# A change to a kernel

A Trainium2 kernel in raw Bass. Each change is traced through the code before it is run; then its result is given, and at the end why.

## The inputs

From the reference program:

~~~python
D_MODEL = 1024
BATCH = 1
SEQ = 256
DEPTH = 1
D_RNN = 1024
RNN_BLOCKS = 8
RNN_BW = D_RNN // RNN_BLOCKS
CONV_W = 4
LRU_C = 8.0
N_HEADS = 8
HEAD_DIM = 128
D_ATTN = N_HEADS * HEAD_DIM
MOBA_BLOCK = 256
MOBA_TOPK = 3
Q_CHUNK = 32
N_BRANCH = 2
D_FF = 2816
FFN_CONV_W = 3
D_IN = 2 * D_RNN + 3 * D_ATTN + N_BRANCH * D_MODEL
EPS = 1e-6
NEG = -1e30
ROPE_THETA = 10000.0
BLOCK = 128
HEAD_DIM_2 = 64
SWA_HEADS = 8
SWA_KV_HEADS = 2
SWA_GROUP = SWA_HEADS // SWA_KV_HEADS
WINDOW = 128
MLA_HEADS = 8
MLA_NOPE_DIM = 64
MLA_ROPE_DIM = 32
MLA_V_DIM = 64
MLA_QK_DIM = MLA_NOPE_DIM + MLA_ROPE_DIM
Q_LORA_RANK = 384
KV_LORA_RANK = 256
D_FF_2 = -(-8 * D_MODEL // (3 * 256)) * 256
IN_SIZES = [
    SWA_HEADS * HEAD_DIM_2,
    SWA_KV_HEADS * HEAD_DIM_2,
    SWA_KV_HEADS * HEAD_DIM_2,
    Q_LORA_RANK,
    KV_LORA_RANK,
    MLA_ROPE_DIM,
    D_MODEL,
    D_MODEL,
]
IN_WIDTH = int(sum(IN_SIZES))
IN_OFFSETS = [int(v) for v in np.cumsum(IN_SIZES)[:-1]]
def setup_inputs(seed=0):
    out = dict(first_inputs(seed))
    for name, value in second_inputs(seed + 1).items():
        if name != "x":
            out[name + "_2"] = value
    return out
def setup_inputs(seed=0):
    import zlib
    import numpy as np
    out = dict(_drawn_inputs(seed))
    spreads = {}
    factors = {'norm1_g': 6.286,
     'conv_b': 3.466,
     'b_r': 8.0,
     'b_i': 8.0,
     'q_norm_g': 8.0,
     'k_norm_g': 8.0,
     'norm2_g': 3.353,
     'ffn_conv_b': 8.0,
     'mix_norm_g_2': 8.0,
     'swa_sinks_2': 165.083,
     'q_norm_g_2': 8.0,
     'kv_norm_g_2': 8.0,
     'ffn_norm_g_2': 13.455,
     'final_norm_g_2': 23.969}
    for name, (base, spread) in spreads.items():
        noise = np.random.default_rng([zlib.crc32(name.encode()), seed]).standard_normal(out[name].shape)
        drawn = base * np.exp(spread * noise) if base else spread * noise
        out[name] = __import__('jax').numpy.asarray(drawn.astype(out[name].dtype))
    for name, factor in factors.items():
        out[name] = (out[name] * factor).astype(out[name].dtype)
    return out
~~~

## The kernel

This version passes the check below. Parts that the changes do not touch are left out, as marked.

~~~python
import numpy as np
import concourse.bass as bass
from concourse import mybir
from contextlib import ExitStack
P = 128
SEQ = 256
HALVES = SEQ // P
D = 1024
KD = D // P
FF = 2816
FT = FF // P
HEADS = 8
SLAB = 2048
WIDE = SLAB // KD
RING = 3
EPS = 1e-6
NEG = -1e30
KW = 4
FKW = 3
D_IN2 = 3488
SEQ_COLS = 1440
QLAT, KVLAT = 384, 256
OFF_KA, OFF_VA, OFF_QL, OFF_KVL, OFF_KR = 512, 640, 768, 1152, 1408
MLA_D, NOPE, ROPE, VD = 96, 64, 32, 64
PARAMS = ("norm1_g", "conv_w", "conv_b", "b_r", "b_i", "lru_lambda", "norm2_g", "mix_norm_g_2", "ffn_norm_g_2",
          "q_norm_g_2", "kv_norm_g_2", "q_norm_g", "k_norm_g", "ffn_conv_w", "ffn_conv_b")
PCOLS = (KD, KW * KD, KD, KD, KD, KD, KD, KD, KD, QLAT // P, KVLAT // P, 1, 1, FKW * FT, FT)
# ... lines 28 to 48 left out
SLABS = len(PLAN)
STEPS = FF // WIDE
S_XR, S_G, S_RI, S_Q, S_K, S_V, S_GATE, S_PR, S_PA, S_OUT = 0, 4, 8, 9, 13, 17, 21, 29, 33, 37
S_RNN = S_Q + 1
S2_SEQ, S2_GA, S2_UQ, S2_UKV, S2_GB = FFN1 + 33, FFN1 + 39, FFN1 + 43, FFN1 + 45, FFN1 + 46
S2_OSWA, S2_OMLA, S2_OUT = FFN1 + 50, FFN1 + 52, FFN1 + 54
def strip_width(s):
    return SEQ_COLS - 4 * WIDE if S2_GA - 2 <= s < S2_GA else 2 * WIDE
def strip_of(s):
    if S_Q <= s < S_GATE:
        return (s - S_Q) // 2
    if S2_SEQ <= s < S2_GA:
        return (s - S2_SEQ) // 2
    return None
# ... lines 63 to 81 left out
GROUPS = group_plan()
GROUP_OF = {(s, i): g for g, (s, i, _) in enumerate(GROUPS)}
def bank_plan():
    banks, last, before = [], {}, []
# ... lines 86 to 98 left out
BANK, BEFORE = bank_plan()
def emptied(g):
    who = GROUPS[g][2]
    return who, sum(1 for x in GROUPS[:g + 1] if x[2] == who)
LAG_S, LAG_E, LAG_N, LAG_PT, LAG_PV = 1, 2, 3, 4, 5
def steps_at(s):
    if S_GATE <= s < S_PR + LAG_PV:
        return [s - S_GATE]
    if S2_GA <= s <= S2_OMLA:
        first = sum(STEPS_AT[:s - S2_GA])
        return [100 + first + i for i in range(STEPS_AT[s - S2_GA])]
    return []
STEPS_AT = [0, 2, 2, 1, 1, 1, 1, 2, 2, 2, 2, 2, 2, 1]
def early_att(s):
    return S_GATE < s < S_PA or S2_GA < s < S2_OUT
def late_cut(s):
    return S2_UQ <= s <= S2_UKV
def gate_of(s):
    if S2_GA <= s < S2_UQ:
        return s - S2_GA
    if S2_GB <= s < S2_OSWA:
        return s - S2_GB + S2_UQ - S2_GA
    return None
def unit_of(step):
    if 0 <= step < HEADS:
        return step
    if 100 <= step < 100 + 2 * HEADS:
        return step - 100 + HEADS
    return None
def program(nc, t):
    f32, f32r = mybir.dt.float32, mybir.dt.float32r
    ALU, ACT, AX = mybir.AluOpType, mybir.ActivationFunctionType, mybir.AxisListType.X
    with ExitStack() as ctx:
        def sb(name, shape, dt=f32):
            return ctx.enter_context(nc.sbuf_tensor(name, shape, dt))
        def sem(name):
            return ctx.enter_context(nc.semaphore(name))
# ... lines 136 to 138 left out
        pairs = [(sb(f"ahi{i}", [P, KD, SEQ], f32r), sb(f"alo{i}", [P, KD, SEQ], f32r)) for i in range(2)]
        ACT2 = sb("ahilo2", [P, KD, 2 * SEQ], f32r)
        pairs.append((ACT2[:, :, 0:SEQ], ACT2[:, :, SEQ:2 * SEQ]))
        X = sb("x_res", [P, KD, SEQ])
        XA = sb("xa", [P, SLAB])
        GG = sb("gg", [P, SLAB])
        VV = sb("vv", [P, SLAB])
        T0 = sb("gate0", [P, KD, SEQ])
        T1 = sb("gate1", [P, KD, SEQ])
        QK = sb("qk", [P, 2 * SLAB])
# ... lines 149 to 186 left out
        SQ = VV[:, :].rearrange("p (k n) -> p k n", k=KD)
# ... lines 188 to 197 left out
        def kv_parts(bank, h, c):
            src = bank[:, :].rearrange("p (n d) -> p n d", n=4)
            return ((kf[:, h, 4 * c:4 * c + 4, 0:NOPE], src[:, :, 0:NOPE]),
                    (vb[:, h, 4 * VD * c:4 * VD * c + 4 * VD].rearrange("p (n d) -> p n d", n=4), src[:, :, NOPE:P]))
# ... lines 202 to 216 left out
        pp = [ctx.enter_context(nc.psum_tensor(f"pp{i}", [P, 2, 512], f32)) for i in range(4)]
        ps = [pp[i // 2][:, i % 2, :] for i in range(8)]
        UP, GATE = pp[3], pp[0]
        def strip_banks(strip):
            return (ps[6], ps[7]) if strip % 2 == 0 else (ps[4], ps[5])
        PST, PSS, PSPT, PSPV, PSA, PSB = ps[2], (ps[3], ps[7]), (ps[4], ps[6]), ps[5], ps[6], ps[7]
        def sums_banks(n):
            return {0: (PSA, PSB), 2: (ps[2], ps[3])}.get(n, (ps[3], None))
# ... lines 225 to 245 left out
        aT, aTe, aS, aM, aE, aN, aPT, aPTe, aPV, aH, aL = (sem(n) for n in (
            "att_T", "att_T_out", "att_S", "att_max", "att_exp", "att_norm", "att_PT", "att_PT_out",
            "att_PV", "yb_hi", "yb_lo"))
# ... lines 249 to 258 left out
        POOL_MERGES = 2
        CQ_ROUND = ((0, 1), (2, 3), (4,))
# ... lines 261 to 274 left out
        def x_value(n, c):
            if n == 0:
                return in_x[c // 4], 16
            if n == 2:
                return x_ready, c // 2 + 1
            return bank_free["dve"], emptied(GROUP_OF[((S_OUT if n == 1 else S2_OUT) + c // 2, 0)])[1]
        def raw_value(s):
            return 32 * (s // RING + 1)
# ... lines 283 to 285 left out
            def halves(slot, src_of, view):
                for a in range(2):
                    e.dma_start(view[64 * a:64 * a + 64], src_of(a)).then_inc(raw_in[slot], 16)
# ... lines 289 to 320 left out
            def load_cols(s, slot, name, j, free=True):
                if free:
                    e.wait_ge(lo_ready, s - RING + 1)
                src = t[name][0].rearrange("(k a p) n -> a p k n", a=2, p=64)
                view = raw[slot][:, :].rearrange("p (k n) -> p k n", k=KD)
                halves(slot, lambda a: src[a][:, :, bass.ts(j, WIDE)], view)
            def load_down(s, slot, name, j):
                e.wait_ge(lo_ready, s - RING + 1)
                src = t[name][0].rearrange("(j k a p) n -> a p j k n", k=2, a=2, p=64)
                view = raw[slot][:, :].rearrange("p (k n) -> p k n", k=2)
                halves(slot, lambda a: src[a][:, j], view)
            def ffn(base, up, gate, down, then=None):
                load_cols(base, base % RING, up, 0)
                load_cols(base + 1, (base + 1) % RING, gate, 0)
                if then:
                    then()
                with e.Fori(1, STEPS) as j:
                    s = j * 3 + (base - 1)
                    load_cols(s, (base + 2) % RING, up, j)
                    load_cols(s + 1, base % RING, gate, j)
                    load_down(s + 2, (base + 1) % RING, down, j - 1)
                load_down(base + 3 * STEPS - 1, (base + 3 * STEPS - 1) % RING, down, STEPS - 1)
# ... lines 343 to 358 left out
            def gains():
                e.wait_ge(m_lo, 2 * (4 - POOL_MERGES))
                e.wait_ge(m_lo_pool, 2 * POOL_MERGES)
                e.dma_start(fing, t["final_norm_g"].rearrange("(a n) -> a n", a=1).to_broadcast([P, D])).then_inc(
                    in_fing, 16)
# ... lines 364 to 370 left out
        def _(e):
            count = [0]
            def link(ins):
                count[0] += 1
                ins.then_inc(act_step, 1)
                e.wait_ge(act_step, count[0])
            def hi(slot, raw_v, used):
                e.wait_ge(raw_in[slot], raw_v)
                if used:
                    e.wait_ge(*used)
                e.activation(whi[slot][:, :], raw[slot][:, :], ACT.Copy).then_inc(hi_ready, 1)
            def pre(s):
                if s < SLABS:
                    hi(s % RING, raw_value(s), used_value(s - RING) if s >= RING else None)
            def free_bank(ins):
                ins.then_inc(bank_free["act"], 1)
            def norm_hi(n, gains, h_dst, chunks):
                for c in chunks:
                    e.wait_ge(*x_value(n, c))
                    e.activation(h_dst[:, c, :], X[:, c, :], ACT.Copy, scale=gains[:, c:c + 1]).then_inc(h_hi, 1)
            def squares(n, i):
                e.activation(SQ[:, 2 * i:2 * i + 2, :], X[:, 2 * i:2 * i + 2, :], ACT.Square).then_inc(sq_ready, 1)
            def roots(n, seq):
                e.wait_ge(ssum, n + 1)
                if seq:
                    e.activation(root2[:, :], sums_banks(n)[1][:, 0:2], ACT.Sqrt, bias=epst[:, :], scale=1.0 / D).then_inc(rms_root2, 1)
                e.activation(root[:, :], sums_banks(n)[0][:, 0:SEQ], ACT.Sqrt, bias=epst[:, :], scale=1.0 / D).then_inc(rms_root, 1)
            def att(step):
                kind_base = 0 if step < 100 else 100
                u = unit_of(step)
                if u is not None and not (8 <= u < 16 and u % 2):
                    n_t = t_count(u)
                    b = tbuf(u)
                    e.wait_ge(aT, n_t)
                    if n_t > 2:
                        e.wait_ge(aS, last_reader_of_tbuf(u))
                    d = MLA_D if u >= 16 else P
                    if u < 8:
                        e.activation(qT[:, b, :], PST[:, 0:SEQ], ACT.Copy)
                        e.activation(kT[:, b, :], PST[:, SEQ:2 * SEQ], ACT.Copy, scale=qkg[:, :]).then_inc(aTe, 1)
                    else:
                        e.activation(qkT[0:d, b, :, :], PST[0:d, :].rearrange("p (i n) -> p i n", i=2),
                                     ACT.Copy).then_inc(aTe, 1)
                u = unit_of(step - LAG_PT) if step - LAG_PT >= kind_base else None
                if u is not None:
                    e.wait_ge(aPT, u + 1)
                    if u >= 2:
                        e.wait_ge(aPV, u - 1)
                    e.activation(pT[:, u % 2, :], PSPT[u % 2][:, 0:3 * P], ACT.Copy).then_inc(aPTe, 1)
                u = unit_of(step - LAG_PV) if step - LAG_PV >= kind_base else None
                if u is not None:
                    e.wait_ge(aPV, u + 1)
                    rows, chunk = yb_place(u)
                    e.activation(pairs[2][0][rows, chunk, :], PSPV[rows, 0:SEQ], ACT.Copy).then_inc(aH, 1)
                u = unit_of(step - LAG_E) if step - LAG_E >= kind_base else None
                if u is not None:
                    e.wait_ge(aM, u + 1)
                    if u >= 3:
                        e.wait_ge(aPT, u - 2)
                    for h in range(HALVES):
                        cols = slice(0, P) if h == 0 else slice(P, 3 * P)
                        if u < 8:
                            scale = cq[:, 0, h, u:u + 1]
                        else:
                            scale = (64 ** -0.5) if u < 16 else MLA_D ** -0.5
                        ins = e.activation(pr[:, u % 3, cols], sm[:, u % 2, cols], ACT.Exp,
                                           bias=nb[:, u % 3, h:h + 1], scale=scale,
                                           accum_out=sums[:, u % 3, h:h + 1])
                    if 8 <= u < 16:
                        hd = swa_head(u)
                        ins = e.activation(esink[:, u % 3, :], nb[:, u % 3, :], ACT.Exp,
                                           bias=sinks[:, 0, hd:hd + 1])
                    ins.then_inc(aE, 1)
# ... lines 444 to 455 left out
            def xa_parts(s):
                e.wait_ge(xa_ready, s + 1)
                e.activation(pairs[1][0][:, 2 * s:2 * s + 2, :], xa[:, 2 * s:2 * s + 2, :], ACT.Copy).then_inc(xa_hi, 1)
            for s in range(S_XR, S_G):
                if s == S_XR:
# ... lines 461 to 491 left out
            def decays(chunks):
                for m in chunks:
                    e.activation(decay[:, m, :], T0[:, m, :], ACT.Exp, scale=sp[:, 2, m:m + 1], bias=sp[:, 2, m:m + 1])
                    e.activation(T0[:, m, :], T0[:, m, :], ACT.Tanh, scale=sp[:, 7, m:m + 1],
                                 bias=sp[:, 7, m:m + 1]).then_inc(t_ready, 1)
            def evac_strip(s, dst, col):
                g = GROUP_OF[(s, 0)]
                width = strip_width(s)
                e.wait_ge(group_done, g + 1)
                for h, bank in enumerate(strip_banks(strip_of(s))):
                    free_bank(e.activation(dst[:, h, col:col + width], bank[:, 0:width], ACT.Copy,
                                           scale=rstd_sq[:, h:h + 1]))
                e.wait_ge(bank_free["act"], emptied(g)[1])
            def rnn_chunk(m):
                if m >= 2:
                    e.wait_ge(ya_ready, m - 1)
                e.activation(rnn_sq[:, m % 2, :], T0[:, m, :], ACT.Sqrt).then_inc(sqt_ready, 1)
            def head_squares(s, dst, col):
                if strip_of(s):
                    e.wait_ge(head_sums, strip_of(s))
                for h in range(HALVES):
                    ins = e.activation(sq_heads[:, h, :], dst[:, h, col:col + 512], ACT.Square)
                ins.then_inc(head_sq, 1)
# ... lines 515 to 537 left out
            def gate_tile(i):
                return (T0 if i < 4 else T1)[:, 2 * (i % 4):2 * (i % 4) + 2, :]
            def merge_parts(first, n0):
                def run(i):
                    e.wait_ge(merged, n0 + i + 1)
                    e.activation(pairs[0][0][:, 2 * i:2 * i + 2, :], T0[:, 2 * i:2 * i + 2, :],
                                 ACT.Copy).then_inc(m_hi, 1)
                return run
            e.wait_ge(ya_lo, KD)
            mp = merge_parts(S_PA, 0)
            for s in range(S_GATE, FFN1):
                for step in steps_at(s):
                    att(step)
                if early_att(s):
                    pre(s + 2)
                last = s in (S_OUT - 1, FFN1 - 1)
                if not last and not early_att(s + 1):
                    pre(s + 3)
                if S_PA <= s < S_OUT:
                    mp(s - S_PA)
                if s >= S_OUT:
                    i = s - S_OUT
                    norm_hi(1, pcol[:, G2:G2 + KD], pairs[2][0], (2 * i, 2 * i + 1))
                    squares(1, i)
                if last:
# ... lines 563 to 567 left out
            def ffn(which, base, n0, func):
                g_up = GROUP_OF[(base, 0)]
                free0 = emptied(g_up)[1]
                def cross(j, i, dst, banks):
                    e.wait_ge(group_done, j * 2 + (g_up + i + 1))
                    e.activation(dst, banks[:, :, SEQ:2 * SEQ], ACT.Copy).then_inc(f_cross, 1)
                def post(j, pre_a, pre_b, pre_c, last=False):
                    cross(j, 0, upn[:, :, FKW - 1:] if which == 1 else cv, UP)
                    pre_a()
                    cross(j, 1, gt, GATE)
                    if not last:
                        pre_b()
                    if which == 1:
# ... lines 581 to 584 left out
                    e.activation(buf, buf, func).then_inc(f_glu, 1)
                    if not last:
                        pre_c()
                    e.wait_ge(f_act, j + (n0 + 1))
                    if not last and not (isinstance(j, int) and j == 0):
                        e.wait_ge(down_used, j + n0 // STEPS * (STEPS - 1))
                    e.activation(act_parts[last][0], actf, ACT.Copy).then_inc(f_hi, 1)
# ... lines 592 to 596 left out
                def hi_at(j, off):
                    used = (down_used, j + n0 // STEPS * (STEPS - 1)) if off == 4 else (group_done, j * 2 + (g_up + off - 1))
                    hi((base + off) % RING, j * 32 + 32 * ((base + off) // RING + 1), used)
# ... lines 600 to 603 left out
            ffn(1, FFN1, 0, ACT.Gelu_apprx_tanh)
            norm_hi(2, pcol[:, MIXG:MIXG + KD], pairs[0][0], range(KD))
            for i in range(4):
                squares(2, i)
# ... lines 608 to 624 left out
            def cq_parts(r):
                e.wait_ge(cq_T, r + 1)
                for c in CQ_ROUND[r]:
                    e.activation(pairs[1][0][:, c, :], (PSA, PSPT[0], PSA)[r][:, SEQ * (c % 2):SEQ * (c % 2) + SEQ],
                                 ACT.Copy, scale=pcol[:, QLG + c:QLG + c + 1]).then_inc(cq_hi, 1)
            for s in range(S2_GA, FFN2):
                steps = steps_at(s)
                for step in steps[:1]:
                    att(step)
                if early_att(s) and not late_cut(s):
                    pre(s + 2)
                for step in steps[1:]:
                    att(step)
                if s == S2_GA + 1:
                    cq_parts(0)
# ... lines 640 to 663 left out
                if s >= S2_OUT:
                    i = s - S2_OUT
                    norm_hi(3, pcol[:, FFNG:FFNG + KD], pairs[2][0], (2 * i, 2 * i + 1))
                    squares(3, i)
                if last:
                    pre(s + 3)
                if gate_of(s - 1) is not None:
                    i = gate_of(s - 1)
                    e.wait_ge(bank_free["dve"], emptied(GROUP_OF[(s - 1, 0)])[1])
# ... lines 673 to 676 left out
                for c in range(2):
                    ins = e.activation(VV[:, 0:512], ps[2 + 2 * h + c][:, :], ACT.Square,
                                       accum_out=fin[:, 2 * h + c:2 * h + c + 1])
                    link(ins)
                link(e.activation(fin2[:, h:h + 1], fin[:, 2 * h:2 * h + 1], ACT.Identity,
                                  bias=fin[:, 2 * h + 1:2 * h + 2]))
                e.activation(fin2[:, 2 + h:3 + h], fin2[:, h:h + 1], ACT.Sqrt, bias=epst[:, :],
                             scale=1.0 / D).then_inc(fin_root, 1)
        @block.vector
        def _(e):
            count = [0]
            def link(ins):
                count[0] += 1
                ins.then_inc(dve_step, 1)
                e.wait_ge(dve_step, count[0])
            def lo(s, slot):
                e.wait_ge(hi_ready, s + 1)
                e.tensor_tensor(wlo[slot][:, :], raw[slot][:, :], whi[slot][:, :].bitcast(f32),
                                ALU.subtract).then_inc(lo_ready, 1)
            def pre(s):
                if s < SLABS:
                    lo(s, s % RING)
            def bc2(ap, n):
                return ap.unsqueeze(1).to_broadcast([P, n, SEQ])
            def norm_lo(n, gains, lo_dst, hi_src, chunks):
                for c in chunks:
                    e.wait_ge(*x_value(n, c))
                    e.wait_ge(h_hi, KD * n + c + 1)
                    e.scalar_tensor_tensor(lo_dst[:, c, :], X[:, c, :], gains[:, c:c + 1],
                                           hi_src[:, c, :].bitcast(f32), ALU.mult, ALU.subtract).then_inc(h_lo, 1)
            def inv(n, seq):
                if seq:
                    e.wait_ge(rms_root2, n // 2 + 1)
                    e.reciprocal(rstd_sq[:, :], root2[:, :]).then_inc(rstd2_ready, 1)
                e.wait_ge(rms_root, n + 1)
                e.reciprocal(rstd_bc[:, :], root[:, :]).then_inc(rstd_ready, 1)
                e.wait_ge(rstd_ready, n + 1)
            def normed(g, dst):
                e.wait_ge(group_done, g + 1)
                e.tensor_tensor(dst, ps[BANK[g]][:, :].rearrange("p (m n) -> p m n", m=2), bc2(rstd_bc[:, :], 2),
                                ALU.mult).then_inc(bank_free["dve"], 1)
            def att(step):
                kind_base = 0 if step < 100 else 100
                u, un, ul = (unit_of(step - lag) if step - lag >= kind_base else None
                             for lag in (LAG_S, LAG_N, LAG_PV))
                if un is not None:
                    e.wait_ge(aE, un + 1)
                    if 8 <= un < 16:
                        link(e.tensor_tensor(sums[:, un % 3, :], sums[:, un % 3, :], esink[:, un % 3, :], ALU.add))
                    link(e.reciprocal(rinv[:, un % 2, :], sums[:, un % 3, :]))
                    e.tensor_scalar(pr[:, un % 3, 0:P], pr[:, un % 3, 0:P], rinv[:, un % 2, 0:1], None, ALU.mult)
                    e.tensor_scalar(pr[:, un % 3, P:3 * P], pr[:, un % 3, P:3 * P], rinv[:, un % 2, 1:2], None,
                                    ALU.mult).then_inc(aN, 1)
                if u is not None:
                    e.wait_ge(aS, u + 1)
                    if u >= 2:
                        e.wait_ge(aE, u - 1)
                    link(e.tensor_tensor(sm[:, u % 2, :], PSS[u % 2][:, 0:3 * P],
                                         masks[:, 1 if 8 <= u < 16 else 0, :], ALU.add))
                    e.reduce_max(mx[:, u % 2, 0:1], sm[:, u % 2, 0:P], AX)
                    link(e.reduce_max(mx[:, u % 2, 1:2], sm[:, u % 2, P:3 * P], AX))
                    if u < 8:
                        e.tensor_tensor(nb[:, u % 3, :], mx[:, u % 2, :], cq[:, 1, :, u], ALU.mult).then_inc(aM, 1)
                    elif u < 16:
                        hd = swa_head(u)
                        e.tensor_scalar(nb[:, u % 3, :], mx[:, u % 2, :], -(64 ** -0.5), sinks[:, 1, hd:hd + 1],
                                        ALU.mult, ALU.min).then_inc(aM, 1)
                    else:
                        e.tensor_scalar(nb[:, u % 3, :], mx[:, u % 2, :], -(MLA_D ** -0.5), None,
                                        ALU.mult).then_inc(aM, 1)
                if ul is not None:
                    e.wait_ge(aH, ul + 1)
                    rows, chunk = yb_place(ul)
                    e.tensor_tensor(pairs[2][1][rows, chunk, :], PSPV[rows, 0:SEQ],
                                    pairs[2][0][rows, chunk, :].bitcast(f32), ALU.subtract).then_inc(aL, 1)
            e.memset(epst[:, :], EPS)
            for b in range(2):
                e.memset(xrp[:, b, :, 0:KW - 1], 0.0)
            e.memset(ones[:, :], 1.0).then_inc(consts, 1)
            e.wait_ge(in_par, 16)
            for half, cut, done in ((0, first_hi, first_lo), (1, hi_ready, lo_ready)):
                cols = slice(SLAB // 2 * half, SLAB // 2 * (half + 1))
                e.wait_ge(cut, 1)
                e.tensor_tensor(wlo[0][:, cols], raw[0][:, cols], whi[0][:, cols].bitcast(f32),
                                ALU.subtract).then_inc(done, 1)
                norm_lo(0, pcol[:, G1:G1 + KD], pairs[0][1], pairs[0][0], range(4 * half, 4 * half + 4))
            e.tensor_scalar(halfb[:, :], pcol[:, BR:BR + 16], 0.5, None, ALU.mult)
            e.tensor_tensor(qkg[:, :], pcol[:, QG:QG + 1], pcol[:, KG:KG + 1], ALU.mult)
            link(e.tensor_scalar(sp[:, 2, :], pcol[:, LAM:LAM + KD], -1.0, None, ALU.mult))
            link(e.tensor_tensor(sp[:, 0, :], sp[:, 2, :], pcol[:, LAM:LAM + KD], ALU.max))
            e.tensor_scalar(sp[:, 3, :], sp[:, 2, :], 0.0, None, ALU.max).then_inc(sp_in, 1)
            pre(1)
            pre(2)
            inv(0, True)
            def taps(s):
                e.wait_ge(tap0, s + 1)
                for k in range(1, KW):
                    for m in range(2):
                        c = 2 * s + m
                        w = CONVW + KD * k + c
                        if k > 1:
                            e.wait_ge(dve_step, count[0] - 1)
                        ins = e.scalar_tensor_tensor(xa[:, c, :], xrp[:, s % 2, m, k:k + SEQ], pcol[:, w:w + 1],
                                                     xa[:, c, :], ALU.mult, ALU.add)
                        if (k, m) != (KW - 1, 1):
                            count[0] += 1
                            ins.then_inc(dve_step, 1)
                ins.then_inc(xa_ready, 1)
            for s in range(S_XR, S_G):
                if s >= 2:
                    e.wait_ge(xa_ready, s - 1)
                normed(GROUP_OF[(s, 0)], xrp[:, s % 2, :, KW - 1:])
                if s:
                    taps(s - 1)
                pre(s + 3)
            for s in range(S_G, S_RI):
                i = s - S_G
                normed(GROUP_OF[(s, 0)], gg[:, 2 * i:2 * i + 2, :])
                if i == 0:
                    taps(S_G - 1)
# ... lines 797 to 827 left out
            for s in range(S_Q, S_GATE):
                if s != S_V:
                    pre(s + 3)
                    if 0 <= s - S_RNN < KD:
                        rnn_chunk(s - S_RNN)
                if s <= S_V and s > S_Q and (s - S_Q) % 2 == 0:
                    strip = strip_of(s - 1)
                    e.wait_ge(head_sq, strip + 1)
# ... lines 836 to 840 left out
                if s == S_V + 1:
                    e.wait_ge(sink_T, 1)
                    link(e.tensor_copy(sinks[:, 0, :], PST[:, 8:8 + HEADS]))
                    e.tensor_scalar(sinks[:, 1, :], sinks[:, 0, :], -1.0, None, ALU.mult).then_inc(sink_ready, 1)
                    e.wait_ge(qk_ss, 1)
# ... lines 846 to 848 left out
                    for h in range(HALVES):
                        kk = k_s[:, h, :].rearrange("p (n d) -> p n d", n=HEADS)
                        ins = e.tensor_tensor(kk, kk, ssqk[:, 1, h, :].unsqueeze(2).to_broadcast([P, HEADS, P]),
                                              ALU.mult)
                    ins.then_inc(qk_scaled, 1)
            def gate_tile(i):
                return (T0 if i < 4 else T1)[:, 2 * (i % 4):2 * (i % 4) + 2, :]
            def gate(s, i):
                normed(GROUP_OF[(s, 0)], gate_tile(i))
            def branch(g, tiles, dst):
                e.wait_ge(group_done, g + 1)
                e.scalar_tensor_tensor(dst[:, tiles, :], dst[:, tiles, :], 1.0,
                                       ps[BANK[g]][:, :].rearrange("p (m n) -> p m n", m=2),
                                       ALU.add, ALU.mult).then_inc(bank_free["dve"], 1)
                e.wait_ge(bank_free["dve"], emptied(g)[1])
            def nothing():
                pass
            def merge(i, n0, cut):
                tiles = slice(2 * i, 2 * i + 2)
                e.tensor_tensor(T0[:, tiles, :], T0[:, tiles, :], T1[:, tiles, :], ALU.add).then_inc(merged, 1)
                cut()
                if i >= POOL_MERGES:
                    e.wait_ge(m_hi, n0 + i + 1)
                    e.tensor_tensor(pairs[0][1][:, tiles, :], T0[:, tiles, :], pairs[0][0][:, tiles, :].bitcast(f32),
                                    ALU.subtract).then_inc(m_lo, 1)
            def residual(s, i):
                g = GROUP_OF[(s, 0)]
                e.wait_ge(group_done, g + 1)
                e.scalar_tensor_tensor(X[:, 2 * i:2 * i + 2, :], ps[BANK[g]][:, :].rearrange("p (m n) -> p m n", m=2),
                                       0.5, X[:, 2 * i:2 * i + 2, :], ALU.mult, ALU.add).then_inc(bank_free["dve"], 1)
            for s in range(S_GATE, FFN1):
                for step in steps_at(s):
                    att(step)
                if early_att(s):
                    pre(s + 2)
# ... lines 884 to 896 left out
                if S_OUT <= s < FFN1:
                    i = s - S_OUT
                    residual(s, i)
                    cut()
                    norm_lo(1, pcol[:, G2:G2 + KD], pairs[2][1], pairs[2][0], (2 * i, 2 * i + 1))
                if s < S_PA:
                    cut()
                if last:
                    pre(s + 3)
            def ffn(which, base, n0, n):
# ... lines 907 to 911 left out
                LINKS = 6 if which == 1 else 1
                state = [0]
                def both_parts(dst, banks, j, i):
                    e.wait_ge(f_cross, j * 2 + (2 * n0 + i + 1))
                    return e.tensor_tensor(dst, banks[:, :, 0:SEQ], dst, ALU.add)
                def llink(j, ins):
                    state[0] += 1
                    ins.then_inc(chain, 1)
                    e.wait_ge(chain, j * LINKS + state[0])
                def post(j, pre_a, pre_b, pre_c, last=False):
# ... lines 922 to 925 left out
                    llink(j, e.tensor_tensor(dst, dst, bc2(rstd_bc[:, :], 2), ALU.mult))
                    if not last:
                        pre_a()
                    if which == 1:
                        for m in range(2):
                            def col(k):
                                c = j * 2 + (k * FT + m)
                                return fcol[:, bass.ds(c, 1)]
# ... lines 934 to 950 left out
                    e.tensor_tensor(actf, cv, gt, ALU.mult).then_inc(f_act, 1)
                    if not last:
                        pre_c()
                    e.wait_ge(f_hi, j + (n0 + 1))
                    e.tensor_tensor(act_parts[last][1], actf, act_parts[last][0].bitcast(f32), ALU.subtract).then_inc(f_lo, 1)
                    if last:
                        pre_b()
# ... lines 958 to 968 left out
            for b in range(4):
# ... lines 970 to 972 left out
                if b:
                    norm_lo(2, pcol[:, MIXG:MIXG + KD], pairs[0][1], pairs[0][0], (2 * b - 2, 2 * b - 1))
            norm_lo(2, pcol[:, MIXG:MIXG + KD], pairs[0][1], pairs[0][0], (6, 7))
            pre(S2_SEQ + 1)
            pre(S2_SEQ + 2)
            def rope_queries(a):
                if a == 0:
                    e.wait_ge(in_misc, 16 * 7)
                    e.wait_ge(bank_free["act"], U2_FREE[1])
                src = u2[:, :, 256 * a:256 * a + 256].rearrange("p h (n d) -> p h n d", n=4)
                dst = q_r[:, :, :].rearrange("p h (n b d) -> p h b n d", b=2, d=64)[:, :, a]
                x1, x2 = src[:, :, :, 0:32], src[:, :, :, 32:64]
                cos, sin = (ropeA[:, c, :, :].unsqueeze(2).to_broadcast([P, HALVES, 4, 32]) for c in range(2))
                t0, t1, t2, t3 = (rope_t[:, i, :].rearrange("p (h n d) -> p h n d", h=HALVES, n=4) for i in range(4))
                if a:
                    e.wait_ge(rope_q, a)
                e.tensor_tensor(t0, x1, cos, ALU.mult)
                e.tensor_tensor(t1, x2, sin, ALU.mult)
                e.tensor_tensor(t2, x2, cos, ALU.mult)
                link(e.tensor_tensor(t3, x1, sin, ALU.mult))
                e.tensor_tensor(dst[:, :, :, 0:32], t0, t1, ALU.subtract)
                e.tensor_tensor(dst[:, :, :, 32:64], t2, t3, ALU.add).then_inc(rope_q, 1)
            for s in range(S2_SEQ, S2_GA):
                pre(s + 3)
                if s == S2_SEQ + 1:
                    inv(2, True)
                if S2_SEQ + 2 <= s < S2_SEQ + 4:
                    rope_queries(s - S2_SEQ - 2)
            e.wait_ge(cq_ss, 1)
            e.reciprocal(ss2[:, :, :], r2[:, :, :]).then_inc(cq_r, 1)
            e.wait_ge(cq_r, 1)
            for h in range(HALVES):
                for i, off, width in ((0, OFF_QL, QLAT), (1, OFF_KVL, KVLAT)):
                    ins = e.tensor_scalar(u2[:, h, off:off + width], u2[:, h, off:off + width], ss2[:, i, h:h + 1],
                                          None, ALU.mult)
            ins.then_inc(cq_s, 1)
            def cq_parts(r):
                e.wait_ge(cq_hi, (2, 4, 5)[r])
                for c in CQ_ROUND[r]:
                    e.scalar_tensor_tensor(pairs[1][1][:, c, :],
                                           (PSA, PSPT[0], PSA)[r][:, SEQ * (c % 2):SEQ * (c % 2) + SEQ],
                                           pcol[:, QLG + c:QLG + c + 1],
                                           pairs[1][0][:, c, :].bitcast(f32), ALU.mult,
                                           ALU.subtract).then_inc(cq_lo, 1)
            def kv_evac(i):
                g = GROUP_OF[(S2_UKV, i)]
                e.wait_ge(group_done, g + 1)
                for dst, src in kv_parts(ps[BANK[g]], i // 2, 0):
                    ins = e.tensor_copy(dst, src)
                ins.then_inc(bank_free["dve"], 1)
            for s in range(S2_GA, FFN2):
                steps = steps_at(s)
                if s == S2_UKV:
                    kv_evac(0)
                for step in steps[:1]:
                    att(step)
                if early_att(s) and not late_cut(s) and s < S2_OUT - 1:
                    pre(s + 2)
                for step in steps[1:]:
                    att(step)
                if S2_OSWA <= s < S2_OMLA:
                    e.wait_ge(gate_t, 12)
                    c = 4 * (s - S2_OSWA)
                    branch(GROUP_OF[(s, 0)], slice(c, c + 2), T0)
                if s == S2_GA + 1:
                    cq_parts(0)
                    cq_parts(1)
                if s == S2_GA + 2:
                    cq_parts(2)
                if gate_of(s) is not None:
                    gate(s, gate_of(s))
                if s == S2_UKV:
                    kv_evac(2)
                if S2_UQ <= s <= S2_UKV:
                    pre(s + 2)
                if S2_OSWA <= s < S2_OMLA:
                    c = 4 * (s - S2_OSWA) + 2
                    branch(GROUP_OF[(s, 1)], slice(c, c + 2), T0)
                if S2_OMLA <= s < S2_OUT:
                    e.wait_ge(gate_t, 16)
                    for i in range(2):
                        c = 2 * (s - S2_OMLA) + i
                        branch(GROUP_OF[(s, i)], slice(2 * c, 2 * c + 2), T1)
                        merge(c, 4, (lambda: pre(s + 2)) if s == S2_OUT - 1 and i == 0 else nothing)
                if S2_OUT <= s < FFN2:
                    i = s - S2_OUT
                    residual(s, i)
                    if s < FFN2 - 1:
                        pre(s + 3)
                    norm_lo(3, pcol[:, FFNG:FFNG + KD], pairs[2][1], pairs[2][0], (2 * i, 2 * i + 1))
                if s in (S2_OUT - 1, FFN2 - 1):
                    pre(s + 3)
            ffn(2, FFN2, STEPS, 3)
            e.wait_ge(in_fing, 16)
            for h in range(HALVES):
                e.wait_ge(fin_root, h + 1)
                link(e.reciprocal(finr[:, h:h + 1], fin2[:, 2 + h:3 + h]))
                for c in range(2):
                    cols = slice(512 * c, 512 * c + 512)
                    e.scalar_tensor_tensor(outp[:, h, cols], ps[2 + 2 * h + c][:, :], finr[:, h:h + 1],
                                           fing[:, cols], ALU.mult, ALU.mult).then_inc(y_ready, 1)
        @block.gpsimd
        def _(e):
            def fold(n):
                for i in range(1, 4):
                    e.wait_ge(sq_ready, 4 * n + i + 1)
                    if i > 1:
                        e.wait_ge(folded, 3 * n + i - 1)
                    e.tensor_tensor(SQ[:, 0:2, :], SQ[:, 0:2, :], SQ[:, 2 * i:2 * i + 2, :], ALU.add).then_inc(folded, 1)
                e.wait_ge(folded, 3 * n + 3)
                e.tensor_tensor(SQ[:, 0, :], SQ[:, 0, :], SQ[:, 1, :], ALU.add).then_inc(sq_fold, 1)
            fold(0)
            for s in range(S_XR, S_G):
                e.wait_ge(xa_hi, s + 1)
                e.tensor_tensor(pairs[1][1][:, 2 * s:2 * s + 2, :], xa[:, 2 * s:2 * s + 2, :],
                                pairs[1][0][:, 2 * s:2 * s + 2, :].bitcast(f32), ALU.subtract).then_inc(xa_lo, 1)
            e.wait_ge(group_done, GROUP_OF[(S_RI, 7)] + 1)
            for m in range(KD):
                ya = rnn_t[:, 2 + m % 2, :]
                e.wait_ge(ya_ready, m + 1)
                e.tensor_copy(pairs[1][0][:, m, :], ya).then_inc(ya_hi, 1)
                e.wait_ge(ya_hi, m + 1)
                e.tensor_tensor(pairs[1][1][:, m, :], ya, pairs[1][0][:, m, :].bitcast(f32),
                                ALU.subtract).then_inc(ya_lo, 1)
            def merge_parts(n0):
                for i in range(POOL_MERGES):
                    tiles = slice(2 * i, 2 * i + 2)
                    e.wait_ge(m_hi, n0 + i + 1)
                    e.tensor_tensor(pairs[0][1][:, tiles, :], T0[:, tiles, :], pairs[0][0][:, tiles, :].bitcast(f32),
                                    ALU.subtract).then_inc(m_lo_pool, 1)
            merge_parts(0)
            fold(1)
            fold(2)
            steps = [0]
            def link(ins):
                steps[0] += 1
                ins.then_inc(pool_step, 1)
                e.wait_ge(pool_step, steps[0])
            def rotate(src1, src2, dst1, dst2, cos, sin, n, w, done=None):
                def t3(i):
                    return rope_p[:, i, 0:n * w].rearrange("p (n w) -> p n w", n=n)
# ... lines 1114 to 1118 left out
                link(e.tensor_tensor(t3(3), src1, s_, ALU.mult))
                link(e.tensor_tensor(dst1, t3(0), t3(1), ALU.subtract))
                ins = e.tensor_tensor(dst2, t3(2), t3(3), ALU.add)
                if done:
# ... lines 1123 to 1134 left out
            for h in range(HALVES):
# ... lines 1136 to 1139 left out
                ins = e.tensor_copy(kf[:, h, :, NOPE:MLA_D],
                                    krr[:, h, :].unsqueeze(1).to_broadcast([P, HEADS, ROPE]))
            ins.then_inc(rope_k, 1)
            for i in range(2):
                for h in range(HALVES):
                    e.wait_ge(bank_free["act"], emptied(GROUP_OF[(S2_UQ + i, h)])[1])
                    src = qb[:, h, 4 * i:4 * i + 4]
                    rotate(src[:, :, 64:80], src[:, :, 80:96], src[:, :, 64:80], src[:, :, 80:96],
                           ropeB[:, 0, h, :], ropeB[:, 1, h, :], 4, 16, mla_ready if i and h else None)
            merge_parts(4)
            fold(3)
        @block.tensor
        def _(e):
            def three(out, lhs, rhs, first, last):
                e.matmul(out, lhs[0], rhs[0], start=first, stop=False, skip_group_check=True)
                e.matmul(out, lhs[0], rhs[1], start=False, stop=False, skip_group_check=True)
                return e.matmul(out, lhs[1], rhs[0], start=False, stop=last, skip_group_check=True)
            def bank_ready(g):
                s, i = GROUPS[g][:2]
                if s in (S2_GA, S2_GA + 1):
                    e.wait_ge(bank_free["dve"], emptied(GROUP_OF[(FFN1, 2 * STEPS - 1)])[1])
                elif BANK[g] < 2 and g >= 2:
                    who, n = emptied(BEFORE[g])
                    e.wait_ge(bank_free[who], n)
                elif s == S_RI and i >= 4:
                    e.wait_ge(bank_free["act"], emptied(GROUP_OF[(S_RI, i - 4)])[1])
                elif s == S2_OSWA + 1:
# ... lines 1167 to 1169 left out
            def weights(slot, k, cols, width):
                return tuple(w[slot][:, width * k:width * (k + 1)][:, cols] for w in (whi, wlo))
            def always(k):
                pass
            def feature_tiles(out, slot, kk, width, act, tiles, k0=0, ready=always):
                for k in range(kk):
                    ready(k)
                    for n, (c, o) in enumerate(tiles):
                        ins = three(out[:, o:o + SEQ], weights(slot, k, slice(c, c + P), width),
                                    (act[0][:, k0 + k, :], act[1][:, k0 + k, :]), n == 0 and k == 0, k == kk - 1)
                return ins
            def feature_pairs(out, slot, ready):
                for k in range(KD):
                    ready(k)
                    w = [weights(slot, k, slice(P * m, P * m + P), WIDE) for m in range(2)]
                    for m in range(2):
                        e.matmul(out[:, m, :], w[m][0], ACT2[:, k, :], start=k == 0, stop=False, skip_group_check=True)
                    for m in range(2):
                        ins = e.matmul(out[:, m, 0:SEQ], w[m][1], ACT2[:, k, 0:SEQ], start=False, stop=k == KD - 1,
                                       skip_group_check=True)
                return ins
            def positions(out, slot, kk, width, act, cols, halves_, k0=0, ready=always):
                for k in range(kk):
                    ready(k)
                    for n, (h, o) in enumerate(halves_):
                        ins = three(out[:, o:o + cols.stop - cols.start],
                                    tuple(a[:, k0 + k, P * h:P * h + P] for a in act),
                                    weights(slot, k, cols, width), n == 0 and k == 0, k == kk - 1)
                return ins
            def strips(s, act, ready):
                strip, half = strip_of(s), PLAN[s][2][1]
                width = strip_width(s)
                if half == 0 and strip >= 2:
                    e.wait_ge(bank_free["act"], emptied(GROUP_OF[(s - 3, 0)])[1])
                for k in range(4):
                    ready(4 * half + k)
                    for h, out in enumerate(strip_banks(strip)):
                        ins = three(out[:, 0:width], tuple(a[:, 4 * half + k, P * h:P * h + P] for a in act),
                                    weights(s % RING, k, slice(0, width), width), k == 0 and half == 0,
                                    k == 3 and half == 1)
                ins.then_inc(group_done, 1)
            def sums(n, seq):
                e.wait_ge(sq_fold, n + 1)
                e.wait_ge(consts, 1)
                if seq:
                    for h in range(HALVES):
                        e.matmul(sums_banks(n)[1][:, h:h + 1], SQ[:, 0, P * h:P * h + P], ones[:, 0:1], start=True, stop=True,
                                 skip_group_check=True)
                e.matmul(sums_banks(n)[0][:, 0:SEQ], ones[:, :], SQ[:, 0, :], start=True, stop=True).then_inc(ssum, 1)
            def att(step):
                kind_base = 0 if step < 100 else 100
                u = unit_of(step)
# ... lines 1222 to 1274 left out
                if u is not None:
                    e.wait_ge(aPTe, u + 1)
                    if u >= 1:
                        e.wait_ge(aL, u)
                    if u < 8:
                        v = [v_s[:, h, P * u:P * u + P] for h in range(2)]
# ... lines 1281 to 1289 left out
            def merge_ready(block, k):
                i = k // 2
                if i < POOL_MERGES:
                    e.wait_ge(m_lo_pool, POOL_MERGES * block + i + 1)
                else:
                    e.wait_ge(m_lo, (4 - POOL_MERGES) * block + i - POOL_MERGES + 1)
            def slab(s, act, layout="feature", ready=always, hook=None):
# ... lines 1297 to 1306 left out
                for i in range(n):
# ... lines 1308 to 1310 left out
                    steps = steps_at(s)
                    def at(k, steps=steps, i=i):
                        places = [(0, 2), (0, 5)] if s == S2_GB else [(0, 0), (0, 4) if n == 1 else (1, 0)]
                        for place, step in zip(places, steps):
                            if place == (i, k):
                                att(step)
                        if hook and (i, k) == (0, 4):
                            hook()
                        if s == 0 and k == KD // 2:
                            e.wait_ge(lo_ready, 1)
                        ready(k)
# ... lines 1322 to 1340 left out
            for s in range(S_XR, FFN1):
                if s == S_RI:
                    e.wait_ge(xa_lo, 4)
                if s == S_V:
                    e.wait_ge(in_misc, 16 * 7)
                    e.wait_ge(rstd_ready, 1)
                    e.wait_ge(bank_free["act"], emptied(GROUP_OF[(S_RI, 7)])[1])
                    e.matmul(PST[:, 8:8 + HEADS], ones[0:1, :], rowt[:, :], start=True, stop=True).then_inc(sink_T, 1)
                ready = {
                    S_XR: lambda k: e.wait_ge(h_lo, k + 1),
                    S_PR: lambda k: e.wait_ge(ya_lo, k + 1),
                    S_PA: lambda k: e.wait_ge(aL, k + 1),
                    S_OUT: lambda k: merge_ready(0, k),
                }.get(s, always)
# ... lines 1355 to 1362 left out
                def turned():
                    for c in range(KD):
                        e.wait_ge(*x_value(n, c))
                        for h in range(HALVES):
                            e.matmul(ps[2 + 2 * h + c // 4][:, P * (c % 4):P * (c % 4) + P],
                                     X[:, c, P * h:P * h + P], ident[:, :], start=(c % 4 == 0), stop=False,
                                     is_transpose=True, skip_group_check=True)
                def wide(j, s, slot, i, free, ready=always):
                    e.wait_ge(lo_ready, s + 1)
                    free()
                    feature_pairs((UP, GATE)[i], slot, ready).then_inc(group_done, 1)
# ... lines 1374 to 1402 left out
                def step(j, first=False):
                    s = j * 3 + (base - 1)
                    for i in range(2):
                        wide(j, s + i, (base + 2 + i) % RING, i,
                             lambda: e.wait_ge(bank_free["dve"], (j - 1) * 2 + (free0 + i)))
                    if first and which == 2:
                        e.wait_ge(rms_root, n + 1)
                        turned()
                    down(j - 1, s + 2, (base + 4) % RING, first=first and which == 1)
# ... lines 1412 to 1417 left out
            def cq_transposes(r):
                e.wait_ge(cq_s, 1)
                if r == 2:
                    e.wait_ge(cq_lo, 4)
                for c in CQ_ROUND[r]:
                    for h in range(HALVES):
                        o = SEQ * (c % 2) + P * h
                        ins = e.transpose((PSA, PSPT[0], PSA)[r][:, o:o + P],
                                          u2[:, h, OFF_QL + P * c:OFF_QL + P * c + P], ident[:, :])
                ins.then_inc(cq_T, 1)
            for s in range(S2_SEQ, FFN2):
                ready = {
                    S2_SEQ: lambda k: e.wait_ge(h_lo, 2 * KD + k + 1),
                    S2_UQ: lambda k: e.wait_ge(cq_lo, k + 1),
                    S2_UKV: lambda k: e.wait_ge(cq_lo, 3 + k + 1),
                    S2_OSWA: lambda k: e.wait_ge(aL, 8 + 2 * k + 2),
                    S2_OMLA: lambda k: e.wait_ge(aL, 16 + 2 * k + 2),
                    S2_OUT: lambda k: merge_ready(1, k),
                }.get(s, always)
# ... lines 1437 to 1442 left out
def t_count(u):
    return u + 1 if u < 8 else 8 + (u - 8) // 2 + 1 if u < 16 else 12 + u - 16 + 1
def tbuf(u):
    return (t_count(u) - 1) % 2
def last_reader_of_tbuf(u):
    n = t_count(u) - 2
    return max(v for v in range(24) if t_count(v) == n) + 1
def swa_head(u):
    return (u - 8) // 2 + 4 * ((u - 8) % 2)
def yb_place(u):
    if u < 8:
        return slice(0, P), u
    b = u % 2
    return slice(64 * b, 64 * b + 64), (u - 8) // 2
_INS = ['w_in', 'w_r', 'w_i', 'w_proj_rnn', 'w_proj_attn', 'w_out', 'w_up', 'w_gate', 'w_down', 'w_in_2',
        'swa_sinks_2', 'w_uq_2', 'w_ukv_2', 'w_o_swa_2', 'w_o_mla_2', 'w_out_2', 'w_gate_2', 'w_up_2',
        'w_down_2', 'final_norm_g_2']
def feature_columns(a):
    return np.asarray(a).reshape(-1, P).T
def constants():
    q = np.arange(P)[:, None]
    k = np.arange(P)[None, :]
    causal = np.where(k <= q, 0.0, NEG)
    before = np.where(k > q, 0.0, NEG)
    masks = np.stack([np.concatenate([causal, 0 * causal, causal], 1),
                      np.concatenate([causal, before, causal], 1)], 1).astype(np.float32)
    def rope(dim):
        inv = np.float32(10000.0) ** (-np.arange(0, dim, 2, dtype=np.float32) / np.float32(dim))
        ang = np.arange(SEQ, dtype=np.float32)[:, None] * inv.astype(np.float32)[None, :]
        return np.stack([np.cos(ang), np.sin(ang)]).astype(np.float32)
    return {"ident": np.eye(P, dtype=np.float32), "masks": masks, "rope_a": rope(64), "rope_b": rope(32)}
def kernel(**inputs):
# ... lines 1475 to 1482 left out
    for name, a in given.items():
        arrays[f"in_{name}"] = a
        t[name] = nc.dram_tensor(f"in_{name}", a.shape, mybir.dt.from_np(a.dtype), kind="ExternalInput").ap()
    t["final_norm_g"] = t["final_norm_g_2"]
    t["out"] = nc.dram_tensor("out", (1, SEQ, D), mybir.dt.float32, kind="ExternalOutput").ap()
# ... lines 1488 to 1491 left out
~~~

## The check

Each version is built for the chip and then run in the instruction-level simulator with its race detector on. The run must end, and the outputs must be finite and agree with the reference within bounds. A version can fail by a data race, a semaphore race, a deadlock, NaN or inf, wrong values, a read of memory that it has not written, or a refusal by the build. The simulator fills memory that was never written with NaN and refuses most reads of bytes that still belong to an earlier tile.

## Change 1, to the kernel above

~~~diff
--- before.py
+++ after.py
@@ -719,6 +719,9 @@
                 kind_base = 0 if step < 100 else 100
                 u, un, ul = (unit_of(step - lag) if step - lag >= kind_base else None
                              for lag in (LAG_S, LAG_N, LAG_PV))
+                before = unit_of(step - LAG_PV - 1) if step - LAG_PV - 1 >= kind_base else None
+                if before is not None:
+                    out_lo(before)
                 if un is not None:
                     e.wait_ge(aE, un + 1)
                     if 8 <= un < 16:
@@ -744,11 +747,13 @@
                     else:
                         e.tensor_scalar(nb[:, u % 3, :], mx[:, u % 2, :], -(MLA_D ** -0.5), None,
                                         ALU.mult).then_inc(aM, 1)
-                if ul is not None:
-                    e.wait_ge(aH, ul + 1)
-                    rows, chunk = yb_place(ul)
-                    e.tensor_tensor(pairs[2][1][rows, chunk, :], PSPV[rows, 0:SEQ],
-                                    pairs[2][0][rows, chunk, :].bitcast(f32), ALU.subtract).then_inc(aL, 1)
+                if ul is not None and ul in (7, 8 + 2 * HEADS - 1):
+                    out_lo(ul)
+            def out_lo(u):
+                e.wait_ge(aH, u + 1)
+                rows, chunk = yb_place(u)
+                e.tensor_tensor(pairs[2][1][rows, chunk, :], PSPV[rows, 0:SEQ],
+                                pairs[2][0][rows, chunk, :].bitcast(f32), ALU.subtract).then_inc(aL, 1)
             e.memset(epst[:, :], EPS)
             for b in range(2):
                 e.memset(xrp[:, b, :, 0:KW - 1], 0.0)
~~~

### Trace

1. Hunks.
 - Hunk 1, vector `att`: adds `before = unit_of(step - LAG_PV - 1)`, guarded by `kind_base`, and calls `out_lo(before)` ahead of the normalise part. It touches PSPV (ps[5]), pairs[2][0], pairs[2][1], and semaphores aH (wait) and aL (increment).
 - Hunk 2: the low-part subtract at the end of `att` stays only for units 7 and 8 + 2*8 - 1 = 23. The body moves into a new function `out_lo`, with the same operands, wait and increment.

2. Names and operands. `out_lo` is defined after `att` in the same function body, but the first vector `att` call comes in the `for s in range(S_GATE, FFN1)` loop, after the definition. `before` is a local of `att`. The subtract reads one PSUM tensor and one SBUF tensor and writes SBUF, exactly the old operands, so the rule in the Trainium skill's PSUM page of at most one PSUM tensor input per VectorE instruction is kept.

3. Is every unit subtracted once, in order? First phase: `steps_at` gives steps 0..12 for s = 21..33. Unit 0 now runs at step 6, unit 3 at step 9, unit 6 at step 12, and unit 7 at the end of step 12. That is 8 increments of aL. Second phase: STEPS_AT sums to 21, so steps 100..120. Unit 8 has `before` at step 106, unit 15 at 113, unit 22 at 120, and unit 23 at the end of 120. For steps 100..105, `step - 6` is under 100 and gives None. aL ends at 24, with values in the old order.

4. Is PSPV overwritten before the delayed read? The tensor queue prints, before the PV products, `e.wait_ge(aPTe, u + 1)` and `if u >= 1: e.wait_ge(aL, u)`. PV(u) therefore cannot start before `out_lo(u - 1)` has completed. ACT's earlier read is ordered by `e.wait_ge(aH, u + 1)`. No race on the bank; the price is that tensor now depends on vector's later position.

5. That dependency in phase one. ACT waits for `aPV, u + 1` at step u + 5, so PV(u) must be issued by tensor's step u + 5. The line giving its lag is left out; an earlier lag would only ask for aL sooner. At step 6, PV(1) needs aL >= 1, which vector supplies at the head of its own step 6. Ahead of that, vector has finished `att(5)` and the gate of slab 26, whose group tensor completed before slab 27. At step 9 the same holds with aL >= 4. At step 12 (s = 33) PV(7) needs aL >= 7, given by `out_lo(6)` at the head. The S_PA waits `aL, k + 1` reach 8, given by `out_lo(7)` at the tail. Phase one drains.

6. Slab consumers in phase two. S2_OSWA = S2_GA + 11 begins at step 100 + 16 = 116. Its k = 3 wait is aL >= 16, met by unit 15 at step 113. S2_OMLA has step 120 and needs up to aL >= 24; vector runs `att(120)` before its branches there. These close.

7. Which vector work sits in front of `att` in phase two? The loop reads
 `if s == S2_UKV: kv_evac(0)`
 `for step in steps[:1]: att(step)`.
 So at S2_UKV something precedes the step, unlike elsewhere. `kv_evac(0)` does `e.wait_ge(group_done, g + 1)` with g = GROUP_OF[(S2_UKV, 0)]: it needs the first group of this very slab.

8. Which step is it? S2_UKV = FFN1 + 45 and S2_GA = FFN1 + 39, index 6. The sum of STEPS_AT[:6] is 0+2+2+1+1+1 = 7, and STEPS_AT[6] = 1, so the step is 107. On vector, `before` at 107 is unit_of(101) = 9. aL after unit 9 is 10. On tensor at 107, u = unit_of(102) = 10, and its PV needs `aL >= 10`.

9. Where does tensor place step 107? In `slab`, `places` is `[(0, 0), ...]` for every s other than S2_GB = FFN1 + 46, so the single step takes place (0, 0). `at(k)` calls `att(step)` before `ready(k)`, and the layout functions call ready(k) before emitting k's matmuls. Tensor therefore issues `att(107)` before any matmul of (S2_UKV, 0), and that group's increment comes later still. The rest of `slab` is left out, but this loop is printed.

10. Do the waits form a cycle? Before the edit, unit 9's subtract came at vector step 106, in S2_UKV - 1, ahead of `kv_evac(0)`, so aL was 10 in time. After it:
 - aL at vector's arrival in S2_UKV: unit 8 at step 106 makes it 9.
 - Vector stops in `kv_evac(0)` until (S2_UKV, 0) completes.
 - Tensor stops in `att(107)` at aL >= 10 before starting (S2_UKV, 0).
 - The tenth aL increment is `out_lo(9)`, queued on vector behind `kv_evac(0)`.
 Could another path release it? The printed aL increment exists only in `out_lo`, on vector. The TensorE page of the Trainium skill says matmuls stay in program order, with only LDWEIGHTS pulled ahead, so group 0's matmuls cannot pass the blocked PV. Vector is strict FIFO. ACT can post aH = 10 and aPTe = 11 from its own steps, but neither releases aL. The cycle stands.

11. Could group_done reach g + 1 by other increments? It is a count of groups raised by tensor in issue order, and the later ones also lie behind the blocked PV. `bank_plan` and `group_plan` are partly left out, but `GROUP_OF` enumerates groups and every printed wait uses this counting.

12. Other slabs: S2_GA+1..+5 and S2_GB onward run `att` steps before any vector wait on the same slab's group, and within two-step slabs only `pre` stands between them. The delay does no harm there.

13. Weighing: coverage, operands and the PSPV ordering hold. The cycle at step 107 involves no timing and is met on every schedule, before any output is stored. The forecast is a deadlock between vector's `kv_evac(0)` wait on group_done and tensor's `aL >= 10`.

Verdict before the run: it deadlocks (chance of passing: 4 in 100).

### Result

The version deadlocked.

~~~text
DeadlockException: Deadlock detected!
simulate(): machine quiescent with 36 timeline(s) still parked — deadlock:
  core 0 I-1030: parked on SemWait { wait: SyncWait { sync_type: semaphore, id: 161, ant_name: Some("att_PV"), wait_mode: sem_ge_imm, wait_value: Some(11), wait_reg: None }, receive_overhead_ns: 8 }
  core 0 I-2248: parked on SemWait { wait: SyncWait { sync_type: semaphore, id: 112, ant_name: Some("group_done"), wait_mode: sem_ge_imm, wait_value: Some(85), wait_reg: None }, receive_overhead_ns: 7 }
  core 0 I-2791: parked on SemWait { wait: SyncWait { sync_type: semaphore, id: 165, ant_name: Some("m_hi"), wait_mode: sem_ge_imm, wait_value: Some(5), wait_reg: None }, receive_overhead_ns: 35 }
[cut]
~~~

## Trying a fix

Step 10 found it: group_done 85 fits the `kv_evac(0)` wait, att_PV 11 is ACT's wait for unit 10, and m_hi 5 is Pool's `merge_parts(4)`, further downstream; the rest is cut. The repair here lets `out_lo(9)` run before `kv_evac(0)`.

~~~diff
--- before.py
+++ after.py
@@ -1028,8 +1028,8 @@
             for s in range(S2_GA, FFN2):
                 steps = steps_at(s)
+                for step in steps[:1]:
+                    att(step)
                 if s == S2_UKV:
                     kv_evac(0)
-                for step in steps[:1]:
-                    att(step)
                 if early_att(s) and not late_cut(s) and s < S2_OUT - 1:
                     pre(s + 2)
~~~

Vector reaches `out_lo(9)` without waiting for group 0, so `aL >= 10` is met. The rest of `att(107)` needs aE 13 from ACT's step 106 and aS 15, likely from tensor's `att(107)`, both ahead of group 0. `att` raises no `bank_free`, so its counts and the order of `kv_evac(0)` and `kv_evac(2)` stay. The remaining risk is a left-out wait that relied on the earlier evacuation; the first read of `kf` must already follow `kv_evac(2)`, which makes that unlikely. Chance of passing: 88 in 100.

The patched version passed the check.

The run confirms the cure in the simulator; the patched version was not run on a chip. Change 1 is kept whole. What is given up is `kv_evac(0)` ahead of step 107: the first bank now also waits for that step's normalise and score work. The forecast's "the first read of `kf` must already follow `kv_evac(2)`" was a guess: the lines that read `kf` are left out.

## Why change 1 failed

The rule comes from the code: two in-order engines deadlock when each one's wait is released only by work queued behind the other's wait. Before change 1, `kv_evac(0)` stood ahead of step 107 as well, but unit 9's subtract ended `att(106)`. A chip would hang too: the Trainium skill says VectorE's queue is strict FIFO and matmuls keep program order.

The trace in hindsight. The forecast was right, and by the real cause. Steps 7 to 10 decided it, and they hold. Step 8 takes tensor's lag of 5 without its left-out line. The result supports it: ACT was already waiting for unit 10, so phase one drained. With a lag of 4, the product of unit 1 would likely have hung at step 5, since its aL >= 1 comes only at the head of vector's step 6. Parts of `slab`, and vector's gate calls in phase one, were also unseen. The patched version moved only `kv_evac(0)` behind step 107 and passed, which bears out the cycle.

To carry over. When an increment moves later on an in-order engine, look at each wait that it now stands behind, and ask whether the work that must satisfy that wait first needs the moved increment, directly or through another engine.
